# A change to a kernel

A Trainium2 kernel in raw Bass. Each change is traced through the code before it is run; then its result is given, and at the end why.

## The inputs

From the reference program:

~~~python
D_MODEL = 1024
BATCH = 1
SEQ = 512
DEPTH = 2
N_META = 16
BLOCK = 128
WINDOW = 128
RET_HEADS = 8
RET_QK_DIM = D_MODEL // 16
RET_V_DIM = D_MODEL // 8
ATT_Q_HEADS = 8
ATT_KV_HEADS = 2
ATT_GROUP = ATT_Q_HEADS // ATT_KV_HEADS
ATT_HEAD_DIM = D_MODEL // 16
ROPE_DIM = ATT_HEAD_DIM // 4
ROPE_THETA = 500000.0
XPOS_THETA = 10000.0
D_FF = 4 * D_MODEL
EPS = 1e-6
NEG_INF = -1e30
RET_QK = RET_HEADS * RET_QK_DIM
RET_V = RET_HEADS * RET_V_DIM
ATT_Q = ATT_Q_HEADS * ATT_HEAD_DIM
ATT_KV = ATT_KV_HEADS * ATT_HEAD_DIM
SPLITS = (RET_QK, RET_QK, RET_V, RET_V, ATT_Q, ATT_KV, ATT_KV, D_MODEL, D_MODEL)
D_IN = sum(SPLITS)
DEPTH_2 = 1
CHUNK = 64
MEM_LEN = 256
CONV_W = 4
GDN_HEADS = 4
GDN_DK = 128
GDN_DV = 128
GDN_QK = GDN_HEADS * GDN_DK
GDN_VD = GDN_HEADS * GDN_DV
LRU_DIM = D_MODEL // 2
LRU_BLOCKS = 8
LRU_BW = LRU_DIM // LRU_BLOCKS
LRU_C = 8.0
MIX_DIM = GDN_VD + LRU_DIM
IN_SPLITS = (3 * GDN_QK, GDN_VD, GDN_HEADS, GDN_HEADS, LRU_DIM, LRU_DIM)
XA_HEADS = 4
def setup_inputs(seed=0):
    out = dict(first_inputs(seed))
    for name, value in second_inputs(seed + 1).items():
        if name != "x":
            out[name + "_2"] = value
    return out
def setup_inputs(seed=0):
    import zlib
    import numpy as np
    out = dict(_drawn_inputs(seed))
    spreads = {}
    factors = {'attn_sink': 8.0,
     'gdn_norm_w_2': 5.519,
     'lru_conv_b_2': 5.298,
     'lru_ba_2': 8.0,
     'lru_bx_2': 8.0,
     'norm_xattn_w_2': 8.0,
     'norm_mem_w_2': 8.0,
     'norm_ffn_w_2': 10.461}
    for name, (base, spread) in spreads.items():
        noise = np.random.default_rng([zlib.crc32(name.encode()), seed]).standard_normal(out[name].shape)
        drawn = base * np.exp(spread * noise) if base else spread * noise
        out[name] = __import__('jax').numpy.asarray(drawn.astype(out[name].dtype))
    for name, factor in factors.items():
        out[name] = (out[name] * factor).astype(out[name].dtype)
    return out
~~~

## The kernel

This version passes the check below. Parts that the changes do not touch are left out, as marked.

~~~python
import concourse.bass as bass
from concourse import mybir
from contextlib import ExitStack
D, TT, NM = 1024, 528, 16
C_OFF, N = {}, 0
for _n, _w in [("ident", 128), ("ones", 128), ("onesm", 128), ("eps", 1), ("iota", 128), ("permR", 128), ("permA", 128),
               ("cosR", 528), ("sinR", 528), ("cosA", 528), ("sinA", 528), ("rel", 928),
               ("mA", 400), ("mB", 272), ("mC", 144)]:
    C_OFF[_n] = (N, _w)
    N += _w
C_W = N
C_S = 513
# ... lines 13 to 24 left out
        self.name, self.sem, self.n, self.known, self.seen = name, sem, 0, known, seen
    def tick(self, *event):
        self.n += 1
        if event:
            self.mark(*event)
        return 1
    def mark(self, *event):
        self.seen[self.name, event] = self.n
    def at(self, *event):
        return self.known.get((self.name, event), 1)
class Ring:
# ... lines 36 to 40 left out
    def take(self, *event):
        self.i = (self.i + 1) % len(self.slots)
        slot = self.slots[self.i]
        back = self.back(slot[2])
        slot[2] = event
        slot[3] += 1
        self.seen[self.name, event] = (slot[0], slot[1], slot[3])
        return slot[0], back
# ... lines 49 to 61 left out
def program(nc, A, out, known, seen):
    F, U32, FR = mybir.dt.float32, mybir.dt.uint32, mybir.dt.float32r
    ALU, ACT, AX = mybir.AluOpType, mybir.ActivationFunctionType, mybir.AxisListType
    MUL, ADD, SUB, MAX, MIN = ALU.mult, ALU.add, ALU.subtract, ALU.max, ALU.min
    ctx = ExitStack()
    with ctx:
        MH = ctx.enter_context(nc.sbuf_tensor("MH", [128, MHW], F))
# ... lines 69 to 74 left out
        with nc.sbuf_tensor("CN", [128, C_W - C_S], F) as CN:
            with (nc.sbuf_tensor("QK", [128, 24 * TT], F) as QK,
                  nc.sbuf_tensor("WK", [128, 11696], F) as WK):
# ... lines 78 to 103 left out
        T, V, S, G = (Progress(n, sem(n), known, seen) for n in ("pe_done", "dve_done", "act_done", "pool_done"))
# ... lines 105 to 122 left out
        at = [0]
# ... lines 124 to 134 left out
        con = {n: MH[:, oS_ + o:oS_ + o + w] if o < C_S else CN[:, o - C_S:o - C_S + w] for n, (o, w) in C_OFF.items()}
        eps = con["eps"]
# ... lines 137 to 142 left out
        ps = ring("ps", [0, 2, 4, 6])
# ... lines 144 to 149 left out
        def gemm(e, b, lhs, rhs, n, rows=128):
            for s, lo, hi in segs(n):
                for k in range(len(lhs)):
                    m = e.matmul(PSM[0:rows, b + s, 0:hi - lo], lhs[k], rhs[k][:, lo:hi],
                                 start=(k == 0), stop=(k == len(lhs) - 1))
            return m
# ... lines 156 to 160 left out
        order, first = [], {}
# ... lines 162 to 164 left out
        for l in range(2):
            w_, ro, ao = A["w_in"], A["w_ret_o"], A["w_att_o"]
            stream(("in", l), [w_[l, c] for c in range(22)])
            stream(("fill", l), [w_[l, c] for c in range(22, 46)])
# ... lines 169 to 186 left out
        class Halves:
# ... lines 188 to 195 left out
            def sp(self, e, k):
                for i in range(self.made.get("sp", 0), min(k + 1, len(order))):
                    r, back = self.raw.take(i)
# ... lines 199 to 202 left out
            def act(self, e, k):
                for i in range(self.made.get("act", 0), min(k + 1, len(order))):
                    p, back = self.parts.take(i)
# ... lines 206 to 210 left out
            def dve(self, e, k):
                for i in range(self.made.get("dve", 0), min(k + 1, len(order))):
                    self.made["dve"] = i + 1
                    if i in self.pooled:
                        continue
                    p = self.parts.of(i)
                    e.wait_ge(S.sem, S.at("w", i))
                    e.tensor_tensor(p[:, 1024:2048], self.raw.of(i), p[:, 0:1024].bitcast(F), SUB).then_inc(
                        V.sem, V.tick("w", i))
                    self.raw.give(V, i)
# ... lines 221 to 230 left out
        W = Halves()
        def tile_pe(e, event, i, ws, xs, n, rows=128, ready=None, last=True):
            b, back = ps.take(*event)
# ... lines 234 to 256 left out
        def halves_dve(e, tag, src, w, rs, tmps, n, between=lambda k: None):
            e.wait_ge(S.sem, S.at("rstd", tag))
# ... lines 259 to 278 left out
        def rstd_act(e, tag, n, rs, scale, *done):
# ... lines 280 to 283 left out
            e.activation(rs[:, 0:n], rs[:, 0:n], ACT.Exp, scale=-0.5).then_inc(S.sem, S.tick("rstd", tag))
        def norm_pe(e, tag, n, sqs, count=8):
            b, back = ps.take("ss", tag)
            for q, v in back:
                e.wait_ge(q.sem, v)
            for k in range(count):
                e.wait_ge(S.sem, S.at("sq", tag, k))
                part(e, b, con["ones"], sqs[k % len(sqs)], n, k, count).then_inc(T.sem, T.tick("ss", tag, k))
        def scaled_dve(e, tag, dst, src, w, rs, n):
            e.wait_ge(S.sem, S.at("rstd", tag))
# ... lines 294 to 301 left out
        class Sums:
# ... lines 303 to 319 left out
            def total(self, e, h, b):
                e.wait_ge(G.sem, G.at("acc", self.tag, h, 7))
                lo, hi = self.cut[h]
                e.matmul(PSM[:, b, 0:hi - lo], con["ones"], self.buf(h, 0), start=True, stop=True,
# ... lines 324 to 326 left out
        at[0] = 0
# ... lines 328 to 337 left out
        oS = [wt(i) for i in range(8)]
# ... lines 339 to 341 left out
        sq2 = [WK[:, oX + 1856 + (6 + i) * TT:oX + 1856 + (7 + i) * TT] for i in range(2)]
# ... lines 343 to 359 left out
        def in_pe(e, l):
            if l == 0:
                b, back = ps.take("ss", ("pre", l))
                e.wait_ge(con_in, 32)
                e.wait_ge(V.sem, V.at("acc", ("pre", l), 7))
                gemm(e, b, [con["ones"]], [sq3[0]], TT).then_inc(T.sem, T.tick("ss", ("pre", l), 7))
# ... lines 366 to 368 left out
            def perm(r):
# ... lines 370 to 373 left out
                b, back = ps.take("perm", l, r)
# ... lines 375 to 377 left out
                gemm(e, b, [con["perm" + kind]], [rx[r % 3][:, 0:m]], m).then_inc(T.sem, T.tick("perm", l, r))
            def tok(t):
# ... lines 380 to 382 left out
                for j, (j0, nj) in enumerate(JT):
                    b, back = ps.take("tok", l, t, j)
# ... lines 385 to 388 left out
                    gemm(e, b, xh_ + xl_ + xh_, wh + wh + wl, n, rows=nj).then_inc(T.sem, T.tick("tok", l, t, j))
# ... lines 390 to 412 left out
            else:
                norm_act(e, ("pre", l), hT, TT, rsX, sq3, 1.0 / D, lambda k: e.wait_ge(V.sem, V.at("h2", 0, k)))
            W.act(e, i0 + 1)
            halves_act(e, ("pre", l), ut, TT)
            def tok(t):
                n, cs, dst = toks()[t]
                W.act(e, i0 + cs[-1] + 2)
                for j, (j0, nj) in enumerate(JT):
                    if j % 2:
                        e.wait_ge(T.sem, T.at("tok", l, t, j))
                        e.activation(dst(j, nj), PSM[0:nj, ps.of("tok", l, t, j), 0:n],
                                     ACT.Copy).then_inc(S.sem, S.tick("tok", l, t, j))
                        ps.give(S, "tok", l, t, j)
            for r, (dst, kind, lo) in enumerate(rots(l)):
                m = TT - lo
                W.act(e, i0 + r + 3)
                e.wait_ge(T.sem, T.at("rot", l, r))
                if r >= 3:
                    e.wait_ge(G.sem, G.at("cos", l, r - 3))
                    e.wait_ge(T.sem, T.at("perm", l, r - 3))
                e.activation(fv(rx[r % 3][:, 0:m], m), pv(ps.of("rot", l, r), m), ACT.Copy).then_inc(S.sem, S.tick("x", l, r))
                ps.give(S, "rot", l, r)
            for t in range(5):
                tok(t)
            stage_end(S, ("in", l))
        def in_dve(e, l):
            i0 = first["in", l]
            if l == 0:
                for k in range(1, 8):
                    e.wait_ge(S.sem, S.at("sq", ("pre", l), k))
                    if k > 1:
                        e.wait_ge(V.sem, V.n)
                    e.tensor_tensor(sq3[0], sq3[0], ut[(k - 1) % 3], ADD).then_inc(V.sem, V.tick("acc", ("pre", l), k))
            W.dve(e, i0 + l)
            halves_dve(e, ("pre", l), hT, lambda k: vec(4 * l, k), rsX, ut, TT,
                       between=lambda k: W.dve(e, i0 + 1) if k == 4 else None)
            def sin(r):
                dst, kind, lo = rots(l)[r]
                m, y = TT - lo, ry[r % 2]
                W.dve(e, i0 + r + 3)
                e.wait_ge(T.sem, T.at("perm", l, r))
                e.tensor_tensor(fv(y[:, 0:m], m), pv(ps.of("perm", l, r), m), fv(con["sin" + kind][:, lo:], m),
                                MUL).then_inc(V.sem, V.tick())
                ps.give(V, "perm", l, r)
                e.wait_ge(V.sem, V.n)
                e.wait_ge(G.sem, G.at("cos", l, r))
                e.tensor_tensor(dst[:, lo:], dst[:, lo:], y[:, 0:m], ADD).then_inc(V.sem, V.tick("rot", l, r))
            def tok(t):
                n, cs, dst = toks()[t]
                W.dve(e, i0 + cs[-1] + 2)
                for j, (j0, nj) in enumerate(JT):
                    if j % 2 == 0:
                        e.wait_ge(T.sem, T.at("tok", l, t, j))
                        e.tensor_copy(dst(j, nj), PSM[0:nj, ps.of("tok", l, t, j), 0:n]).then_inc(
                            V.sem, V.tick("tok", l, t, j))
                        ps.give(V, "tok", l, t, j)
            for r in range(12):
                sin(r)
            tok(0)
            sin(12)
            for t in range(1, 5):
                tok(t)
            stage_end(V, ("in", l))
        def in_pool(e, l):
            if l == 1:
                after_all(e, ("ff", 0))
            else:
                e.wait_ge(cn_in, 32)
            for r, (dst, kind, lo) in enumerate(rots(l)):
                e.wait_ge(S.sem, S.at("x", l, r))
                e.tensor_tensor(dst[:, lo:], rx[r % 3][:, 0:TT - lo], con["cos" + kind][:, lo:],
                                MUL).then_inc(G.sem, G.tick("cos", l, r))
            stage_end(G, ("in", l))
        def lg(l, d, h):
            c = oVec + 80 + 16 * l + 8 * d + h
            return MH[:, c:c + 1]
        def head(h, j, nj, c0):
            a, p0 = h // 2, 64 * (h % 2)
            return kr[a][p0:p0 + 64, JT[j][0]:JT[j][0] + nj], qr[a][p0:p0 + 64, c0:]
        def ret_pe(e, l):
# ... lines 493 to 498 stand in the diff
                        k_, q_ = head(h, j, nj, c0)
                        b, back = ps.take("score", l, h, j)
# ... lines 501 to 506 stand in the diff
                if h < 8:
                    b, back = ps.take("ret", l, h)
                    for q, v in back:
                        e.wait_ge(q.sem, v)
                    if h == 0:
                        e.wait_ge(S.sem, S.at("tok", l, 4, 3))
                    for j, (j0, nj) in enumerate(JT):
                        e.wait_ge(V.sem, V.at("decay", l, h, j))
                        part(e, b, vR[0:nj, j, 128 * h:128 * h + 128], sd[(5 * h + j) % 6][0:nj, :], n, j,
                             5).then_inc(T.sem, T.tick("ret", l, h, j))
                if h >= 2:
                    b, back = ps.take("ss", ("ret", l, h - 2))
                    for q, v in back:
# ... lines 520 to 531 stand in the diff
            after_all(e, ("in", l))
            if l == 0:
                all_ = MH[:, oVec + 80:oVec + 112]
                e.activation(all_, all_, ACT.Exp).then_inc(S.sem, S.tick("lg"))
            for h in range(10):
                for n_ in (0, 1) if h == 0 else (h + 1,):
                    if n_ < 8:
                        e.wait_ge(V.sem, V.at("logs", l, n_))
                        e.activation(DT[n_ % 2], DT[n_ % 2], ACT.Exp).then_inc(S.sem, S.tick("decays", l, n_))
                if h >= 2:
                    W.act(e, first["fill", l] + h - 2 + 3)
                    e.wait_ge(T.sem, T.at("g", l, h - 2))
                    if h >= 4:
                        e.wait_ge(G.sem, G.at("gated", l, h - 4))
                    e.activation(fv(gx[h % 2][:, 0:n], n), pv(ps.of("g", l, h - 2), n), ACT.Silu).then_inc(
                        S.sem, S.tick("g", l, h - 2))
                    ps.give(S, "g", l, h - 2)
                if h < 8:
                    e.wait_ge(T.sem, T.at("ret", l, h, 4))
                    e.activation(fv(oS[h][:, 0:n], n), pv(ps.of("ret", l, h), n), ACT.Copy).then_inc(
                        S.sem, S.tick("o", l, h))
                    ps.give(S, "ret", l, h)
                if h >= 2:
                    rstd_act(e, ("ret", l, h - 2), n, sq2[h % 2], 1.0, "var")
                if 1 <= h < 9:
                    e.wait_ge(V.sem, V.at("dev", l, h - 1))
                    if h >= 3:
                        e.wait_ge(V.sem, V.at("normed", l, h - 3))
                    e.activation(sq2[(h - 1) % 2][:, 0:n], oS[h - 1][:, 0:n], ACT.Square).then_inc(S.sem, S.tick("dev2", l, h - 1))
            stage_end(S, ("ret", l))
        def ret_dve(e, l):
            c0 = 16 * l
            n = TT - c0
            after_all(e, ("in", l))
            if l == 0:
                e.wait_ge(S.sem, S.at("lg"))
                for i in (0, 2):
                    ap = MH[:, oVec + 80 + 8 * i:oVec + 88 + 8 * i]
                    e.tensor_scalar(ap, ap, -1.0, None, MUL).then_inc(V.sem, V.tick())
            def logs(h):
                if h < 8:
                    dt = DT[h % 2]
                    e.wait_ge(V.sem, V.n)
                    e.tensor_scalar(dt, con["rel"], lg(l, 0, h), None, MUL).then_inc(V.sem, V.tick())
                    e.wait_ge(V.sem, V.n)
                    e.scalar_tensor_tensor(out=dt, in0=con["rel"], scalar=lg(l, 1, h), in1=dt, op0=MUL,
                                           op1=MIN).then_inc(V.sem, V.tick("logs", l, h))
            logs(0)
            for h in range(10):
                if h == 0:
                    logs(1)
                if h < 8:
                    dt = DT[h % 2]
                    for j, (j0, nj) in enumerate(JT):
                        e.wait_ge(T.sem, T.at("score", l, h, j))
                        if j == 0:
                            e.wait_ge(S.sem, S.at("decays", l, h))
                        i = 5 * h + j
                        if i >= 6:
                            e.wait_ge(T.sem, T.at("ret", l, (i - 6) // 5, (i - 6) % 5))
                        win = dt[0:nj, c0 - j0 + 400:c0 - j0 + 400 + n]
                        e.scalar_tensor_tensor(out=fv(sd[i % 6][0:nj, 0:n], n), in0=pv(ps.of("score", l, h, j), n, nj),
                                               scalar=0.125, in1=fv(win, n), op0=MUL, op1=MUL).then_inc(
                                                   V.sem, V.tick("decay", l, h, j))
                        ps.give(V, "score", l, h, j)
                    if h >= 1:
                        logs(h + 1)
                if h >= 2:
                    W.dve(e, first["fill", l] + h - 2 + 3)
                    o = oS[h - 2]
                    e.wait_ge(S.sem, S.at("rstd", ("ret", l, h - 2)))
                    e.tensor_tensor(o[:, 0:n], o[:, 0:n], sq2[h % 2][:, 0:n], MUL).then_inc(V.sem, V.tick("normed", l, h - 2))
                if 1 <= h < 9:
                    o = oS[h - 1]
                    e.wait_ge(T.sem, T.at("mean", l, h - 1))
                    e.scalar_tensor_tensor(out=fv(o[:, 0:n], n), in0=pv(ps.of("mean", l, h - 1), n), scalar=-1.0,
                                           in1=fv(o[:, 0:n], n), op0=MUL, op1=ADD).then_inc(V.sem, V.tick("dev", l, h - 1))
                    ps.give(V, "mean", l, h - 1)
            stage_end(V, ("ret", l))
        def ret_pool(e, l):
            n = TT - 16 * l
            after_all(e, ("in", l))
            for h in range(8):
                e.wait_ge(S.sem, S.at("g", l, h))
                e.wait_ge(V.sem, V.at("normed", l, h))
                e.tensor_tensor(oS[h][:, 0:n], oS[h][:, 0:n], gx[h % 2][:, 0:n], MUL).then_inc(G.sem, G.tick("gated", l, h))
            stage_end(G, ("ret", l))
        def units(l):
            return [(a, n, half) for a in range(4) for n in ([-1] if l == 0 else []) + [0, 1, 2, 3] for half in range(2)]
        def shape(n):
            if n < 0:
                return 0, 16, [(0, 144)], con["mC"], [1]
            q0 = 16 + 128 * n
            blocks = [m for m in (n - 1, n, n + 1) if 0 <= m < 4]
            lo, hi = 16 + 128 * blocks[0], 16 + 128 * (blocks[-1] + 1)
            if n == 0:
                return q0, 128, [(0, hi)], con["mB"], [m + 1 for m in blocks]
            return q0, 128, [(0, 16), (lo, hi)], con["mA"], [m + 1 for m in blocks]
        heads_out = ring("heads_out", [6])
        def att_pe(e, l):
            us_ = units(l)
            held = ps.drop()
            freed = ps.back(held[2])
            for u in range(len(us_) + 4):
                if u < len(us_):
                    a, n, half = us_[u]
                    p0 = 64 * half
                    q0, nq, ks, mask, blk = shape(n)
                    b, back = ps.take("as", l, u)
                    for q, v in back:
                        e.wait_ge(q.sem, v)
                    o = 0
                    for lo, hi in ks:
                        m = e.matmul(PSM[0:nq, b, o:o + hi - lo], qa[a][p0:p0 + 64, q0:q0 + nq], ka[p0:p0 + 64, lo:hi],
                                     start=True, stop=True, skip_group_check=True)
                        o += hi - lo
                    m.then_inc(T.sem, T.tick("as", l, u))
                if 2 <= u < len(us_) + 2:
                    a, n, half = us_[u - 2]
                    s = sc_r[(u - 2) % 4]
                    q0, nq, ks, mask, blk = shape(n)
                    b, back = ps.take("at", l, u - 2)
                    for q, v in back:
                        e.wait_ge(q.sem, v)
                    e.wait_ge(V.sem, V.at("prob", l, u - 2))
                    e.transpose(PSM[0:16, b + 1, 0:nq], s[0:nq, 0:16], con["ident"][0:nq, 0:nq])
                    for i in range(len(blk)):
                        m = e.transpose(PSM[:, b, 128 * i:128 * i + nq], s[0:nq, 16 + 128 * i:144 + 128 * i],
                                        con["ident"][0:nq, 0:nq])
                    m.then_inc(T.sem, T.tick("at", l, u - 2))
                if u >= 3 and u - 3 < len(us_):
                    a, n, half = us_[u - 3]
                    pt = pt_r[(u - 3) % 3]
                    q0, nq, ks, mask, blk = shape(n)
                    p0 = 64 * half
                    if (half, n) == (0, -1 if l == 0 else 0):
                        _, back = heads_out.take("ao", l, a)
                        for q, v in back + (freed if a == 0 else []):
                            e.wait_ge(q.sem, v)
                    dst = PSM[p0:p0 + 64, 7, 0:16] if n < 0 else PSM[p0:p0 + 64, 6, 128 * n:128 * n + 128]
                    e.wait_ge(V.sem, V.at("pt", l, u - 3))
                    e.wait_ge(S.sem, S.at("pt", l, u - 3))
                    e.matmul(dst, vA[0:16, 0, 64 * half:64 * half + 64], pt[0:16, 0:nq], start=True, stop=False,
                             skip_group_check=True)
                    for i, m_ in enumerate(blk):
                        m = e.matmul(dst, vA[:, m_, 64 * half:64 * half + 64], pt[:, 128 + 128 * i:128 + 128 * i + nq],
                                     start=False, stop=(i == len(blk) - 1), skip_group_check=True)
                    m.then_inc(T.sem, T.tick("ao", l, u - 3))
                for f in fill_at(l, u):
                    fill_pe(e, l, f)
            held[2] = ("att", l)
            ps.add(held)
            stage_end(T, ("att", l))
        def att_pool(e, l):
            so = oVec + 64 + 8 * l
            after_all(e, ("ret", l))
            for u, (a, n, half) in enumerate(units(l)):
                h = a + 4 * half
                q0, nq, ks, mask, blk = shape(n)
                o = sum(hi - lo for lo, hi in ks)
                if u >= 4:
                    e.wait_ge(T.sem, T.at("at", l, u - 4))
                e.tensor_copy(sc_r[u % 4][0:nq, o:o + 1], MH[0:nq, so + h:so + h + 1]).then_inc(G.sem, G.tick("sink", l, u))
            stage_end(G, ("att", l))
        def att_dve(e, l):
            us_ = units(l)
            after_all(e, ("ret", l))
            for u in range(len(us_) + 4):
# ... lines 700 to 720 left out
                    e.wait_ge(T.sem, T.at("at", l, u - 2))
                    if u >= 5:
                        e.wait_ge(T.sem, T.at("ao", l, u - 5))
                    e.tensor_copy(pt_r[(u - 2) % 3][0:16, 0:nq], PSM[0:16, ps.of("at", l, u - 2) + 1, 0:nq]).then_inc(
                        V.sem, V.tick("pt", l, u - 2))
# ... lines 726 to 738 left out
                for f in fill_at(l, u):
                    W.dve(e, first["fill", l] + 8 + f + 3)
            stage_end(V, ("att", l))
        def att_act(e, l):
            us_ = units(l)
            after_all(e, ("ret", l))
            for u in range(len(us_) + 4):
# ... lines 746 to 759 left out
                    e.wait_ge(T.sem, T.at("at", l, u - 2))
# ... lines 761 to 774 left out
                for f in fill_at(l, u):
                    n = TT - 16 * l
                    W.act(e, first["fill", l] + 8 + f + 3)
# ... lines 778 to 784 left out
        def fill_pe(e, l, f):
            c0 = 16 * l
            i = first["fill", l] + 8 + f
# ... lines 788 to 812 left out
        def turn_pe(e, l):
# ... lines 814 to 840 left out
            for c in range(4):
                slots[c], back = ps.take("up", l, 0, c)
# ... lines 843 to 858 left out
        def turn_act(e, l):
# ... lines 860 to 862 left out
            def root(h):
# ... lines 864 to 870 left out
                e.activation(tm[5][:, lo:hi], tm[5][:, lo:hi], ACT.Exp, scale=-0.5).then_inc(
                    S.sem, S.tick("rstd", ("post", l), h))
# ... lines 873 to 910 left out
        def turn_dve(e, l):
            c0 = 16 * l
            n = TT - c0
            def scaled(h, k):
                lo, hi = cut(n)[h]
                e.wait_ge(S.sem, S.at("rstd", ("post", l), h))
# ... lines 917 to 965 left out
        def mix_act(e, l):
# ... lines 967 to 969 left out
            for o in range(8):
                e.activation(goh[o][:, c0:], oS[o][:, 0:n], ACT.Copy).then_inc(S.sem, S.tick("goh", l, o))
            def open_(f):
                e.activation(sg[f][:, 0:n], sg[f][:, 0:n], ACT.Sigmoid).then_inc(S.sem, S.tick("open", l, f))
            for f in (14, 15):
                i = first["fill", l] + 8 + f
# ... lines 976 to 998 left out
        def mix_dve(e, l):
# ... lines 1000 to 1002 left out
            for o in range(8):
                e.wait_ge(S.sem, S.at("goh", l, o))
                e.tensor_tensor(gol[o][:, 0:n], oS[o][:, 0:n], goh[o][:, c0:].bitcast(F), SUB).then_inc(
                    V.sem, V.tick("gol", l, o))
            for f in (14, 15):
                W.dve(e, first["fill", l] + 8 + f + 3)
# ... lines 1009 to 1042 left out
        def ff_pe(e, l):
            c0 = 16 * l
            n = TT - c0
            def up(g):
                for c in range(4) if g else ():
                    i = first["up", l, g] + c
                    tile_pe(e, ("up", l, g, c), i, W.both(i), us(0, n), n)
                    if (g, c) == (1, 0):
                        b, back = ps.take("ss", ("ffpre", l))
# ... lines 1052 to 1054 left out
                        gemm(e, b, [con["ones"]], [tm[4]], n).then_inc(T.sem, T.tick("ss", ("ffpre", l)))
# ... lines 1056 to 1071 left out
            b, back = ps.take("ss", ("ffpost", l))
# ... lines 1073 to 1075 left out
            gemm(e, b, [con["ones"]], [tm[4]], n).then_inc(T.sem, T.tick("ss", ("ffpost", l)))
# ... lines 1077 to 1125 left out
        def ff_dve(e, l):
            c0 = 16 * l
            n = TT - c0
            e.wait_ge(S.sem, S.at("rstd", ("ffpre", l)))
# ... lines 1130 to 1167 left out
            e.wait_ge(S.sem, S.at("rstd", ("ffpost", l)))
# ... lines 1169 to 1175 left out
        at[0] = 128
        oq, ok, ov, oz, oxr, ogt = (place(2048) for _ in range(6))
        okt, ovt, owt, ost, oT = place(2048), place(2048), place(2048), place(512), place(10 * 512)
        at[0] = STAGE - 2048 - 416 - C2_W
# ... lines 1180 to 1213 left out
        ident4 = con["ident"].unsqueeze(1).to_broadcast([128, 4, 128])
# ... lines 1215 to 1222 left out
        def mxp_pe(e):
# ... lines 1224 to 1228 left out
            def lru(i):
                b, back = ps.take("lru", i)
# ... lines 1231 to 1234 left out
                for n in range(2):
                    gemm(e, b + n, [sb(owl + 512 * n + 128 * i, 128)], [xr[i]], T2).then_inc(T.sem, T.tick("lru", i, n))
            def unit(p):
                b, back = ps.take("ss", ("u", p))
                for q, v in back:
                    e.wait_ge(q.sem, v)
                for n in range(2):
                    e.wait_ge(S.sem, S.at("usq", 2 * p + n))
                    gemm(e, b + n, [con["ones"]], [usq[(2 * p + n) % 4]], T2).then_inc(T.sem, T.tick("uss", 2 * p + n))
            for o in range(4):
                tile("cx", o, 0)
            b, back = ps.take("ab")
# ... lines 1247 to 1264 left out
            b, back = ps.take("gc")
# ... lines 1266 to 1270 left out
            e.matmul(PSM[:, b, 16:32], con["ones"], g, start=True, stop=True,
# ... lines 1272 to 1283 left out
            b, back = ps.take("ss", "xm")
            for q, v in back:
                e.wait_ge(q.sem, v)
            for k in range(8):
                e.wait_ge(S.sem, S.at("msq", k))
                part(e, b, con["ones"], msq[k], 256, k, 8).then_inc(T.sem, T.tick("ss", "xm", k))
            for o in range(4):
                tile("z", o, 20)
            for n, src in enumerate((k_, v_)):
                for j in range(4):
                    b, back = ps.take("tm", j, n)
# ... lines 1295 to 1300 left out
                    for h in range(4):
                        m = e.transpose(PSM[:, b, 128 * h:128 * h + 128], src[h][:, 128 * j:128 * j + 128], con["ident"])
                    m.then_inc(T.sem, T.tick("tm", j, n))
        def mxp_act(e):
# ... lines 1305 to 1357 left out
            e.activation(tm2, tm2, ACT.Ln, bias=con["ones"][:, 0:1]).then_inc(S.sem, S.tick())
            e.activation(lt[:, 0:4], lt[:, 0:4], ACT.Ln, bias=con["ones"][:, 0:1]).then_inc(S.sem, S.tick("lt"))
# ... lines 1360 to 1417 left out
            e.activation(mrs, mrs, ACT.Exp, scale=-0.5).then_inc(S.sem, S.tick("rstd", "xm"))
# ... lines 1419 to 1588 left out
        def onorm_pe(e, t):
            b, back = ps.take("ss", ("o", t))
            for q, v in back:
                e.wait_ge(q.sem, v)
            for h in range(4):
                e.wait_ge(S.sem, S.at("osq", t, h))
                m = e.matmul(PSM[:, b + h // 2, 256 * (h % 2):256 * (h % 2) + 256], con["ones"],
# ... lines 1596 to 1635 left out
        def gdn_pe(e):
            def row(j, w):
                Aa, X, N1, Kb, E = bufs[w]
                b, back = ps.take("row", j)
# ... lines 1640 to 1642 left out
                gemm(e, b, [con["ones"]], [E], T2).then_inc(T.sem, T.tick("row", j))
            def products(j):
                b, back = ps.take("kk", j)
# ... lines 1646 to 1655 left out
            def first_half(j, w, n):
                Aa, X, N1, Kb, E = bufs[w]
                b, back = ps.take("n1", j, n)
# ... lines 1659 to 1665 left out
            def second_half(j, w, n):
                Aa, X, N1, Kb, E = bufs[w]
                b, back = ps.take("d", j, n)
# ... lines 1669 to 1682 left out
            def close(j, w):
                Aa, X, N1, Kb, E = bufs[w]
                b, back = ps.take("nw", j)
# ... lines 1686 to 1693 left out
            def step(j):
                b, back = ps.take("vn", j)
# ... lines 1696 to 1707 left out
                b, back = ps.take("to", j)
# ... lines 1709 to 1934 left out
        def xa_pe(e):
# ... lines 1936 to 1952 left out
            def outs(h):
                p = ptr[h % 3]
                for i in range(2):
                    b, back = ps.take("ho", h, i)
# ... lines 1957 to 1959 left out
                    gemm(e, b, [Vv[:, m, 256 * h + 128 * i:256 * h + 128 * i + 128] for m in range(2)],
                         [p[:, 512 * m:512 * m + 512] for m in range(2)], T2).then_inc(T.sem, T.tick("ho", h, i))
            for u in range(19):
                if u < 16:
                    h, n = divmod(u, 4)
                    b, back = ps.take("xs", u)
                    for q, v in back:
                        e.wait_ge(q.sem, v)
                    gemm(e, b, [Qx[2 * h + i][:, 128 * n:128 * n + 128] for i in range(2)], [Kx[2 * h + i] for i in range(2)],
                         256).then_inc(T.sem, T.tick("xs", u))
                if 2 <= u < 18:
# ... lines 1971 to 1979 left out
                    for m_ in range(2):
                        m = e.transpose(PSM[:, b + m_, 128 * n:128 * n + 128], scr[(u - 2) % 4][:, 128 * m_:128 * m_ + 128],
                                        con["ident"])
# ... lines 1983 to 2080 left out
        at[0] = 0
# ... lines 2082 to 2107 left out
        at[0] = oGb + 8192
# ... lines 2109 to 2114 left out
        iota = con["iota"]
# ... lines 2116 to 2177 left out
        def peer_pe(e):
# ... lines 2179 to 2181 left out
            b, back = ps.take("xtm")
            for q, v in back:
                e.wait_ge(q.sem, v)
            for k in range(8):
                for half, x in enumerate((uh[k], ul[k])):
                    m = e.matmul(PSM[:, b + k // 4, 128 * (k % 4):128 * (k % 4) + 128], x[:, 384:512].bitcast(F), con["ident"],
# ... lines 2188 to 2191 left out
            def scores(n):
                for c in range(4):
                    b, back = ps.take("sc", n, c)
# ... lines 2195 to 2204 left out
            def turn(n):
                b, back = ps.take("e12", n)
# ... lines 2207 to 2209 left out
                for i, x in enumerate(chosen_[n]):
                    m = e.transpose(PSM[:, b, 128 * i:128 * i + 128], x, con["ident"])
                m.then_inc(T.sem, T.tick("e12", n))
            def gates(n, t8):
                b, back = ps.take("gates", n, t8)
# ... lines 2215 to 2235 left out
            for j in range(4):
                b, back = ps.take("pd", j)
# ... lines 2238 to 2335 left out
        def peer_dve(e):
# ... lines 2337 to 2478 left out
            for i in range(NB):
# ... lines 2480 to 2484 left out
                if i == 2:
                    e.tensor_tensor(few_e, con["ident"][:, 0:64], con["ident"][:, 64:128], ADD).then_inc(V.sem, V.tick())
# ... lines 2487 to 2609 left out
def constants():
# ... lines 2611 to 2619 left out
    put("onesm", np.full((128, 128), 1 / 128, f))
# ... lines 2621 to 2656 left out
    def put(n, a, at=0):
# ... lines 2658 to 2731 left out
        before, known = known, {}
# ... lines 2733 to 2737 left out
~~~

## The check

Each version is built for the chip and then run in the instruction-level simulator with its race detector on. The run must end, and the outputs must be finite and agree with the reference within bounds. A version can fail by a data race, a semaphore race, a deadlock, NaN or inf, wrong values, a read of memory that it has not written, or a refusal by the build. The simulator fills memory that was never written with NaN and refuses most reads of bytes that still belong to an earlier tile.

## Change 1, to the kernel above

~~~diff
--- before.py
+++ after.py
@@ -493,6 +493,12 @@
             c0 = 16 * l
             n = TT - c0
             e.wait_ge(V.sem, V.at("end", ("in", l)))
+            def mean(h):
+                b, back = ps.take("mean", l, h)
+                for q, v in back:
+                    e.wait_ge(q.sem, v)
+                e.wait_ge(S.sem, S.at("o", l, h))
+                gemm(e, b, [con["onesm"]], [oS[h][:, 0:n]], n).then_inc(T.sem, T.tick("mean", l, h))
             for h in range(10):
                 if h < 8:
                     for j, (j0, nj) in enumerate(JT):
@@ -501,6 +507,8 @@
                         for q, v in back:
                             e.wait_ge(q.sem, v)
                         gemm(e, b, [k_], [q_], n, rows=nj).then_inc(T.sem, T.tick("score", l, h, j))
+                        if h >= 1 and j == 2:
+                            mean(h - 1)
                 if h >= 2:
                     i = first["fill", l] + h - 2
                     tile_pe(e, ("g", l, h - 2), i, W.both(i), us(c0, n), n)
@@ -520,12 +528,8 @@
                         e.wait_ge(q.sem, v)
                     e.wait_ge(S.sem, S.at("dev2", l, h - 2))
                     gemm(e, b, [con["onesm"]], [sq2[h % 2][:, 0:n]], n).then_inc(T.sem, T.tick("var", ("ret", l, h - 2)))
-                if 1 <= h < 9:
-                    b, back = ps.take("mean", l, h - 1)
-                    for q, v in back:
-                        e.wait_ge(q.sem, v)
-                    e.wait_ge(S.sem, S.at("o", l, h - 1))
-                    gemm(e, b, [con["onesm"]], [oS[h - 1][:, 0:n]], n).then_inc(T.sem, T.tick("mean", l, h - 1))
+                if h == 8:
+                    mean(h - 1)
             stage_end(T, ("ret", l))
         def ret_act(e, l):
             n = TT - 16 * l
~~~

### Trace

1. The diff, hunk by hunk.
 - Hunk 1 adds a helper `mean(h)` in `ret_pe`. It takes one `ps` slot, waits for that slot's earlier readers, waits for `S.at("o", l, h)`, and multiplies `con["onesm"]` by `oS[h][:, 0:n]` into the slot, ticking `T` as `("mean", l, h)`.
 - Hunk 2 calls `mean(h - 1)` inside the score loop, after the score of `j == 2`, for `h >= 1` (so h = 1..7, since that block runs for `h < 8`).
 - Hunk 3 removes the old block at the end of each trip `1 <= h < 9`, and keeps `mean(h - 1)` there for `h == 8` only.
 The order of `ps.take` calls, the `T` tick order and the TensorE queue order change. No shapes or operands change.

2. Coverage of events. h = 1..7 give `mean(0)` to `mean(6)`, and h = 8 gives `mean(7)`. That is eight means, as in the old `1 <= h < 9`. The DVE waits `T.at("mean", l, h - 1)` for 1 <= h < 9, the same eight. No name is missing and none is ticked twice.

3. Operands. `con["onesm"]` is at an offset below `C_S`, so it lies in `MH`, and the old block used it too. `oS[h][:, 0:n]` is written by the ACT copy that ticks `"o"`, and the helper waits for exactly that event with its own h. For h - 1 the index matches the old one. TensorE reads SBUF and writes PSUM, which is legal. n is 528 or 512; a slot base of 0, 2, 4 or 6 leaves two banks, and `gemm` cuts with `segs(n)`. Is `oS[h]` read while being rewritten? The next writer is `dev` on DVE, which waits for `"mean"`. This closes on the line `e.wait_ge(T.sem, T.at("mean", l, h - 1))`.

4. Can `mean(h - 1)` itself be reached? It waits for `"o"` of h - 1, which ACT issues in its trip h - 1 after `T.at("ret", l, h - 1, 4)`. TensorE issued ret(h - 1) in trip h - 1, before the scores of trip h. In trip h - 1, ACT work ahead of that copy is `decays`, waiting for `logs`, the weight copies of `W.act`, and the silu of g(h - 3), whose tile TensorE also issued in trip h - 1 and which from trip 4 on waits for Pool's gated(h - 5). Nothing there needs the mean of h - 1, so the new wait is not itself circular.

5. The ring. `ps = ring("ps", [0, 2, 4, 6])` has four slots, and `take` steps `self.i` round them, returning the waits of the slot's former event, `self.back(slot[2])`. So a take waits for the readers of the take four earlier. Takes on TensorE in trip h, now, for 2 <= h <= 7: score 0, score 1, score 2, mean(h - 1), score 3, score 4, g(h - 2), ret(h), ss(h - 2). `tile_pe` shows one `ps.take(*event)`. Some of its lines are left out, and so are those of `Ring`, but the `take` body is printed.

6. Trip h = 1 by hand. The takes are s0, s1, s2, mean(0), s3, s4, ret(1). s3 waits for the reader of s0, decay(1,0); s4 waits for decay(1,1); ret(1) waits for decay(1,2). All are early in DVE trip 1, in the j loop. ret(1) is three after mean(0), not four. DVE trip 1 then runs `logs(2)` and dev(0), which needs only mean(0). No knot here.

7. Trip h = 2. Name the slots relative to s0: s0 at a, s1 at b, s2 at c, mean(1) at d, s3 at a, s4 at b, g(0) at c, ret(2) at d. The question is who gives back slot d. DVE does: `ps.give(V, "mean", l, h - 1)` after the tick `V.tick("dev", l, h - 1)`. So ret(2)'s first matmul stands behind `for q, v in back: e.wait_ge(q.sem, v)` until dev(1) has completed.

8. Where is dev(1) on DVE? In DVE trip 2 the order is: decays (2, 0..4); `logs(3)`; then `if h >= 2`: `e.wait_ge(S.sem, S.at("rstd", ("ret", l, h - 2)))` and the normed(0) product; only then `if 1 <= h < 9`, the dev(1) instruction. So dev(1) stands behind rstd(0). The decays need s3 and s4, which are issued, so DVE does reach that wait.

9. Where is rstd(0)? On ACT in trip 2: decays, silu of g(0), then `e.wait_ge(T.sem, T.at("ret", l, h, 4))` with h = 2 and the copy of o(2), and after that `rstd_act(e, ("ret", l, h - 2), ...)`. So ACT waits for ret(2) before rstd(0). Besides, rstd(0) takes the variance of head 0, whose matmul ticks `("var", ("ret", l, 0))` and is issued by TensorE in trip 2 after the ret block.

10. The circle: TensorE ret(2) waits for DVE dev(1); DVE is held at rstd(0) before dev(1); ACT is held at ret(2, 4) before rstd(0). Waits block their queues, since the engines' streams run in order, and the PSUM page of the Trainium skill describes the ScalarE and VectorE queues as strict FIFO. No other engine increments these events: Pool's gating waits for normed(0), which lies behind the same wait.

11. Could the wait be met by an earlier value? `back` gives the value for the mean(1) event; `V` counts ticks in DVE order, and dev(1) comes after normed(0), so a value for dev(1) cannot be reached by earlier ticks. The lines of `give` and `back` are left out, but the giver is plainly V after dev.

12. Check of the old order, to see that the count is right. There, mean(h - 1) came last in trip h, and the fourth take after it was s3 of trip h + 1, waiting for dev(h - 1) of DVE trip h. By then TensorE had issued ret(h) and var(h - 2), so rstd(h - 2) could run. The old distance was safe; the new one puts ret(h) exactly on mean's slot before var is issued.

13. Remaining places. Trip h = 8: g(6), ss(6), mean(7), with no ret, so nothing there closes a new circle, but it is not reached. No earlier failure shows: before trip 2 the waits match, and no two engines share a bank, as slots are handed over by the ring's waits.

14. Weighing. The circle in step 10 holds on every schedule, at l = 0, h = 2, and is met before any output is formed. No race or value fault precedes it in the printed lines. The forecast is a deadlock among TensorE, VectorE and ScalarE in the retention stage.

Verdict before the run: it deadlocks (chance of passing: 3 in 100).

### Result

The version deadlocked.

~~~text
DeadlockException: Deadlock detected!
simulate(): machine quiescent with 15 timeline(s) still parked — deadlock:
  Core 0: PE waits for DVE, DVE waits for ACT, ACT waits for PE.
  Core 0: PE is stuck at I-1552 (EventSemaphore, just before kernel.py:158): dve_done (Sem101) is 116 and must be >= 118. DVE I-23896 (TensorTensor, kernel.py:607) would add 1, bu
~~~

## Trying a fix

Steps 7 to 10 found this circle. PE's `ret(2)` waits for `dve_done` 118, while DVE stands at 116 before a `TensorTensor`, the `normed(0)` product; by the printed order that is 117 and `dev(1)` is 118. The message is cut after "bu". A repair must put `dev` before the `rstd` wait.

~~~diff
--- before.py
+++ after.py
@@ -601,9 +601,4 @@
                     if h >= 1:
                         logs(h + 1)
-                if h >= 2:
-                    W.dve(e, first["fill", l] + h - 2 + 3)
-                    o = oS[h - 2]
-                    e.wait_ge(S.sem, S.at("rstd", ("ret", l, h - 2)))
-                    e.tensor_tensor(o[:, 0:n], o[:, 0:n], sq2[h % 2][:, 0:n], MUL).then_inc(V.sem, V.tick("normed", l, h - 2))
                 if 1 <= h < 9:
                     o = oS[h - 1]
@@ -612,4 +607,9 @@
                                            in1=fv(o[:, 0:n], n), op0=MUL, op1=ADD).then_inc(V.sem, V.tick("dev", l, h - 1))
                     ps.give(V, "mean", l, h - 1)
+                if h >= 2:
+                    W.dve(e, first["fill", l] + h - 2 + 3)
+                    o = oS[h - 2]
+                    e.wait_ge(S.sem, S.at("rstd", ("ret", l, h - 2)))
+                    e.tensor_tensor(o[:, 0:n], o[:, 0:n], sq2[h % 2][:, 0:n], MUL).then_inc(V.sem, V.tick("normed", l, h - 2))
             stage_end(V, ("ret", l))
         def ret_pool(e, l):
~~~

`dev(h - 1)` then needs only `mean(h - 1)`, which PE issues before `ret(h)`, so the slot comes back without `rstd(h - 2)`. In trip 8 `mean(7)` follows `var(6)`, which waits for `dev2(6)` and so for no later DVE work. The swapped products touch different `oS` tiles, and `sq2` keeps its `normed(h - 3)` guard. The take count is unchanged. The remaining risk is a wait in the left-out weight lines, which looks small. Chance of passing: 90 in 100.

The patched version passed the check.

The run confirms that the reordered DVE block ends the circle at every head and in both layers, though not on a chip, where the patched version was not run. It cures the fault and keeps the early `mean`. What it gives up: `normed(h - 2)` now queues behind `dev(h - 1)`. The try's "A repair must" is too strong: by the printed order, `j == 4` in place of `j == 2` would also serve, since the fourth take after it is in the next trip; that is untried.

## Why change 1 failed

The rule comes from the code: with all four slots in the ring, as here, a `ps` take waits for the reader of the take four earlier, so that reader must not stand, in its own engine's order, behind work that needs the new take or anything PE issues after it. The old order was safe because the fourth take after `mean` fell after its trip, when that trip's `ret` and `var` had been issued.

A chip would hang too (not run): each wait blocks its own in-order stream, and no other engine can raise the counts. The hangs page of the Trainium skill names an unsatisfiable set of semaphore waits among the usual causes of a hang.

The trace in hindsight. Steps 7 to 10 decided it and hold; the message names the same three engines. The distances counted in step 6 also hold. Step 12 is too wide: its fourth take is `s3` of trip h + 1 only up to trip 6, since trips 8 and 9 have no scores; after trips 7 and 8 the later take is another one, which still follows that trip's `var`, so the old order stays safe. Step 11 rested on the left-out `back` and `give`; the message bears it out, since the count still lacks two, which fits `normed(0)` and `dev(1)`. Step 13's bank claim rests on unseen ring lines. The failing run stops too early to test its later trips; the patched version runs them all and passes.

To carry over. When a take from a slot ring moves within a loop, recount which later take lands on its slot and on the slots of the takes that it passed. Then follow each slot's reader through its own engine's order to see whether it waits, directly or through another engine, for something issued after that later take.
